# A change to a kernel

A Trainium2 kernel in Tile. Each change is traced through the code before it is run; then its result is given, and at the end why.

## The inputs

From the reference program:

~~~python
D_MODEL = 1024
BATCH = 1
SEQ = 256
DEPTH = 2
HEAD_DIM = 64
N_HEADS_A = 8
N_KV_A = 2
HPG_A = N_HEADS_A // N_KV_A
N_HEADS_B = 8
N_HEADS = N_HEADS_A + N_HEADS_B
WIDTH_A = N_HEADS_A * HEAD_DIM
WIDTH_B = N_HEADS_B * HEAD_DIM
MIX_WIDTH = WIDTH_A + WIDTH_B
KV_A = N_KV_A * HEAD_DIM
IN_SPLITS = (WIDTH_A, KV_A, KV_A, KV_A, KV_A, KV_A, KV_A, N_HEADS_A * 3, WIDTH_B, WIDTH_B, WIDTH_B)
IN_WIDTH = sum(IN_SPLITS)
CMP_LEN = 32
CMP_STRIDE = 16
CMP_HIDDEN = 256
SEL_BLOCK = 64
SEL_TOPK = 16
WIN_A = 512
NSA_QBLOCK = 64
DIL_PAIRS = ((128, 1), (512, 4), (2048, 16))
N_BUCKETS = 32
MAX_DISTANCE = 2048
D_FF = 2816
N_EXPERTS = 8
TOP_K = 2
D_FF_EXPERT = 3584
MOE_CHUNK = 256
RMS_EPS = 1e-6
NEG = -1e30
SCALE = HEAD_DIM ** -0.5
kernel_name = 'hymba_nsa_dilated_moe_trunk'
_drawn_inputs = setup_inputs
def setup_inputs(seed: int = 0) -> dict:
    key = jax.random.key(seed)
    k = jax.random.split(key, 24)
    n_dense = (DEPTH + 1) // 2
    n_moe = DEPTH // 2
    def nrm(kk, shape, scale):
        return jax.random.normal(kk, shape, jnp.float32) * scale
    def gain(kk, shape):
        return 1.0 + 0.02 * jax.random.normal(kk, shape, jnp.float32)
    return {
        'x': nrm(k[0], (BATCH, SEQ, D_MODEL), 1.0),
        'rel_bias': nrm(k[1], (N_BUCKETS, N_HEADS), 0.5),
        'attn_norm': gain(k[2], (DEPTH, D_MODEL)),
        'w_in': nrm(k[3], (DEPTH, D_MODEL, IN_WIDTH), D_MODEL ** -0.5),
        'nsa_q_norm': gain(k[4], (DEPTH, HEAD_DIM)),
        'nsa_k_norm': gain(k[5], (DEPTH, 3, HEAD_DIM)),
        'cmp_pos': nrm(k[6], (DEPTH, 2, CMP_LEN, HEAD_DIM), 0.1),
        'cmp_w1': nrm(k[7], (DEPTH, 2, CMP_LEN * HEAD_DIM, CMP_HIDDEN), (CMP_LEN * HEAD_DIM) ** -0.5),
        'cmp_b1': nrm(k[8], (DEPTH, 2, CMP_HIDDEN), 0.01),
        'cmp_w2': nrm(k[9], (DEPTH, 2, CMP_HIDDEN, HEAD_DIM), CMP_HIDDEN ** -0.5),
        'dil_q_norm': gain(k[10], (DEPTH, HEAD_DIM)),
        'dil_k_norm': gain(k[11], (DEPTH, HEAD_DIM)),
        'out_norm': gain(k[12], (DEPTH, MIX_WIDTH)),
        'w_out': nrm(k[13], (DEPTH, MIX_WIDTH, D_MODEL), MIX_WIDTH ** -0.5),
        'ffn_norm': gain(k[14], (DEPTH, D_MODEL)),
        'ffn_w_gate': nrm(k[15], (n_dense, D_MODEL, D_FF), D_MODEL ** -0.5),
        'ffn_w_up': nrm(k[16], (n_dense, D_MODEL, D_FF), D_MODEL ** -0.5),
        'ffn_w_down': nrm(k[17], (n_dense, D_FF, D_MODEL), D_FF ** -0.5),
        'router_w': nrm(k[18], (n_moe, D_MODEL, N_EXPERTS), D_MODEL ** -0.5),
        'exp_w_gate': nrm(k[19], (n_moe, N_EXPERTS, D_MODEL, D_FF_EXPERT), D_MODEL ** -0.5),
        'exp_w_up': nrm(k[20], (n_moe, N_EXPERTS, D_MODEL, D_FF_EXPERT), D_MODEL ** -0.5),
        'exp_w_down': nrm(k[21], (n_moe, N_EXPERTS, D_FF_EXPERT, D_MODEL), D_FF_EXPERT ** -0.5),
    }
def setup_inputs(seed=0):
    import zlib
    import numpy as np
    out = dict(_drawn_inputs(seed))
    spreads = {}
    factors = {'nsa_k_norm': 3.559, 'cmp_b1': 3.361, 'dil_q_norm': 2.712, 'dil_k_norm': 3.335}
    for name, (base, spread) in spreads.items():
        noise = np.random.default_rng([zlib.crc32(name.encode()), seed]).standard_normal(out[name].shape)
        drawn = base * np.exp(spread * noise) if base else spread * noise
        out[name] = jnp.asarray(drawn.astype(out[name].dtype))
    for name, factor in factors.items():
        out[name] = (out[name] * factor).astype(out[name].dtype)
    return out
~~~

## The kernel

This version passes the check below. Parts that the changes do not touch are left out, as marked.

~~~python
import math
from contextlib import ExitStack
import numpy as np
import concourse.bass as bass
import concourse.tile as tile
from concourse import mybir
from concourse._compat import with_exitstack
F32 = mybir.dt.float32
F32R = mybir.dt.float32r
BF16 = mybir.dt.bfloat16
I32 = mybir.dt.int32
U32 = mybir.dt.uint32
AF = mybir.ActivationFunctionType
ALU = mybir.AluOpType
AX = mybir.AxisListType
PSUM = bass.MemoryType.PSUM
DRAM = bass.MemoryType.DRAM
S = 256
NT = 2
D = 1024
KD = 8
# ... lines 22 to 25 left out
NE = 8
# ... lines 27 to 30 left out
W_A = 1304
GELU_C = math.sqrt(2.0 / math.pi)
C_ID, C_TRI, C_IOTA, C_BDM, C_VALID, C_END = 0, 128, 256, 386, 394, 396
R_AN, R_FN, R_ON, R_POS, R_B1, R_END = 0, 16, 32, 48, 112, 120
W1_AFTER = 0
MM, TR, ACC = 3, 2, 2
COMPRESS_FIRST = False
# ... lines 38 to 44 stand in the diff
        self.nc, self.specs, self.plain = nc, specs, plain
        self.raw_pool, self.part_pool = raw_pool, part_pool
        self.n_raw, self.n_part = n_raw, n_part
        self.raw = {}
        self.spare = {}
        self.ready = []
        self.loaded = self.used = 0
    def load(self, upto):
        while self.loaded < min(upto, len(self.specs)):
            src, nk, w = self.specs[self.loaded]
            if self.loaded in self.spare:
                t = self.raw_pool.tile([128, 2048], F32, name="raw", tag=self.spare[self.loaded])
            else:
                t = self.raw_pool.tile([128, 2048], F32, name="raw", tag="raw", bufs=self.n_raw)
# ... lines 59 to 61 left out
    def take_raw(self, i):
        self.load(i + 1)
        _, nk, w = self.specs[i]
        return self.raw.pop(i)[:, :nk * w].rearrange("p (k w) -> p k w", w=w)
    def next_raw(self):
        while self.used in self.plain:
            self.used += 1
        raw = self.take_raw(self.used)
        _, nk, w = self.specs[self.used]
# ... lines 71 to 75 left out
    def take(self):
        raw, nk, w = self.next_raw()
        out = []
        step = max(1, 1024 // w // 2 * 2)
        for k in range(0, nk, step):
            m = min(step, nk - k)
            src = raw[:, k:k + m, :].rearrange("p k w -> p (k w)")
            hi = self.part_pool.tile([128, 1024], F32R, name="whi", tag="whi", bufs=self.n_part)
            lo = self.part_pool.tile([128, 1024], F32R, name="wlo", tag="wlo", bufs=self.n_part)
            self.parts(src, hi[:, :m * w], lo[:, :m * w])
            out += [(hi[:, i * w:(i + 1) * w], lo[:, i * w:(i + 1) * w]) for i in range(m)]
        return out
class Flow:
# ... lines 89 to 93 left out
    def hi(self):
        ws = self.ws
        if ws.used < len(ws.specs):
            raw, nk, w = ws.next_raw()
            src = raw.rearrange("p k w -> p (k w)")
            hi = self.pool.tile([128, 2048], F32R, name="whi", tag="ehi", bufs=N_HI)
            ws.nc.scalar.activation(hi, src, AF.Copy)
            self.his.append((src, hi, nk, w))
# ... lines 102 to 109 left out
    def take(self):
        return self.full.pop(0)
@with_exitstack
def trunk_kernel(ctx: ExitStack, tc: tile.TileContext, T: dict, out: bass.AP):
    nc = tc.nc
    pe, act, dve, pool, sp = nc.tensor, nc.scalar, nc.vector, nc.gpsimd, nc.sync
    const = ctx.enter_context(tc.tile_pool(name="const", bufs=1))
    main = ctx.enter_context(tc.tile_pool(name="main", bufs=1))
    ps = ctx.enter_context(tc.tile_pool(name="ps", bufs=2, space=PSUM))
    dram = ctx.enter_context(tc.tile_pool(name="dram", bufs=1, space=DRAM))
    def bank(tag, bufs, name):
        return ps.tile([128, 512], F32, name=name, tag=tag, bufs=bufs)
    def mm_bank(name):
        return bank("mm", MM, name)
    def tr_bank(name):
        return bank("tr", TR, name)
    def cmp_bank(name):
        return bank("cmp", 1, name)
# ... lines 128 to 140 left out
    for l in range(L):
        w = T["w_in"][l]
        for c0, cw in A_CHUNKS:
            cols(w, 0, 4, c0, cw)
            cols(w, 4, 4, c0, cw)
        for i, (c0, cw) in enumerate(B_CHUNKS):
# ... lines 147 to 158 left out
        if l % 2 == 0:
# ... lines 160 to 163 left out
            for c0 in (0, 512):
                for k0 in range(0, KFF, 4):
                    cols(T["ffn_w_down"][l // 2], k0, min(4, KFF - k0), c0, 512)
        else:
            seq = [(e, c) for e in range(NE) for c in range(len(MOE_CHUNKS))]
            first = len(specs)
            for i in range(len(seq) + 1):
# ... lines 171 to 173 left out
                        cols(w, 0, 4, c * 512, 512)
                        cols(w, 4, 4, c * 512, 512)
                if i > 0:
                    pe_, pc = seq[i - 1]
                    for r0 in (0, 2):
# ... lines 179 to 185 stand in the diff
    sp.dma_start(out=vec0, in_=T["attn_norm"].rearrange("l (k p) -> (l k) p", p=128))
    cc = const.tile([128, C_END], F32, name="cc")
    sp.dma_start(out=cc, in_=T["c_pack"])
    for c in range(2):
        for t in range(NT):
            f = slice(c * 512, (c + 1) * 512)
            sp.dma_start(out=h[t][:, f], in_=T["x"][0, t * 128:(t + 1) * 128, f])
# ... lines 193 to 196 left out
    iota = cc[:, C_IOTA:C_IOTA + NE]
    slot = cc[:, C_IOTA + 1:C_IOTA + 129]
# ... lines 199 to 208 left out
    def column(row, n=1):
        first = R_FN if row >= R_FN else R_AN
        return vectors[first][:, row - first:row - first + n]
    def gain(row, l, k):
        return column(row + l * KD + k)
    def late_constants():
        vec1 = const.tile([R_END - R_FN, 128], F32, name="vec1")
        for row, end, v in ((R_FN, R_ON, T["ffn_norm"].rearrange("l (k p) -> (l k) p", p=128)),
                            (R_ON, R_POS, T["out_norm"].rearrange("l (k p) -> (l k) p", p=128)),
                            (R_POS, R_B1, T["cmp_pos"].rearrange("l v (q r) d -> (l v q) (r d)", r=2)),
                            (R_B1, R_END, T["cmp_b1"].rearrange("l v (u p) -> (l v u) p", p=128))):
# ... lines 220 to 235 left out
        hg = const.tile([128, 12], F32, name="hg")
# ... lines 237 to 242 left out
    before = const.tile([128, 128], BF16, name="before")
# ... lines 244 to 254 left out
        sp.dma_start(out=scr, in_=rv)
# ... lines 256 to 262 left out
        for _ in range(3):
# ... lines 264 to 277 left out
    def split_psum(hi, lo, src, scale=None):
        if scale is None:
            act.activation(hi, src, AF.Copy)
            dve.tensor_tensor(out=lo, in0=src, in1=hi.bitcast(F32), op=ALU.subtract)
        else:
            act.activation(hi, src, AF.Copy, scale=scale)
            dve.scalar_tensor_tensor(out=lo, in0=src, scalar=scale, in1=hi.bitcast(F32),
                                     op0=ALU.mult, op1=ALU.subtract)
# ... lines 286 to 298 left out
    def turn_h(c0, cw, ht):
        for k in range(c0 // 128, (c0 + cw) // 128, 2):
# ... lines 301 to 305 left out
            dst = ht[:, k:k + 2, :].rearrange("p k t -> p (k t)")
# ... lines 307 to 310 left out
    def residual(c0, cw, y, scale=None):
# ... lines 312 to 318 left out
        hi = main.tile([128, KD, S], F32R, name="uhi", tag="uhi")
        lo = main.tile([128, KD, S], F32R, name="ulo", tag="ulo")
# ... lines 321 to 328 left out
    def product3(dst, xh, xl, wh, wl, first, last):
        pe.matmul(dst, xh, wh, start=first, stop=False)
        pe.matmul(dst, xl, wh, start=False, stop=False)
        pe.matmul(dst, xh, wl, start=False, stop=last)
    def dense(dst, hi, lo, cw):
        for half in range(2):
# ... lines 335 to 338 left out
    def attention(l, apool, hi, lo, following):
# ... lines 340 to 350 left out
        sp.dma_start(out=tb, in_=bass.AP(tensor=a0.tensor, offset=8 * 512 + 128, ap=[[1, 128], [512, 8], [1, 256]]))
        def back_to_front(tbl, hd, x0, n, step=1):
            last = tbl.shape[-1] - 1 - x0
            return tbl[:, hd, last:(last - n * step if last >= n * step else None):-step]
        rs = row_rstd(h, D, "h")
        qv = main.tile([128, 2, NT, 512], F32, name="qv", tag="x7")
        qa, vb = qv[:, 0], qv[:, 1]
        pa = main.tile([128, NT, W_A - 512], F32, name="pa", tag="x6")
        pb = main.tile([128, NT, 1024], F32, name="pb", tag="x5")
        def project(c0, cw, off=0):
            dst = [mm_bank("pj") for _ in range(NT)]
# ... lines 362 to 366 left out
        def head_rstd(src, n, name, scale=None):
            ss = apool.tile([128, NT, n], F32, name="hss", tag="hss_" + name)
            for t in range(NT):
                sq = apool.tile([128, 512], F32, name="sq", tag="sq", bufs=SQ)
                for i, v in enumerate(src[t]):
                    w = v.shape[-1]
                    act.activation(sq[:, i * w:(i + 1) * w], v, AF.Square,
                                   scale=1.0 if scale is None else scale[:, t:t + 1])
                dve.tensor_reduce(out=ss[:, t, :], in_=sq[:, :n * HD].rearrange("p (n d) -> p n d", d=HD),
                                  axis=AX.X, op=ALU.add)
# ... lines 377 to 380 left out
        def norm_heads(dst, pj, c0, name, paired=False):
            r = head_rstd([[dst[t]] for t in range(NT)], 8, name, rs)
            for t in range(NT):
                o = pj[:, t, c0:c0 + 512]
                if paired:
                    dve.tensor_tensor(out=o.rearrange("p (i g d) -> p g i d", g=2, d=HD),
                                      in0=dst[t].rearrange("p (g i d) -> p g i d", g=2, d=HD),
                                      in1=r[:, t, :].rearrange("p (g i) -> p g i", g=2).unsqueeze(3)
                                      .to_broadcast([128, 2, 4, HD]), op=ALU.mult)
                else:
                    dve.tensor_tensor(out=o.rearrange("p (i d) -> p i d", d=HD),
                                      in0=dst[t].rearrange("p (i d) -> p i d", d=HD),
                                      in1=r[:, t, :].unsqueeze(2).to_broadcast([128, 8, HD]), op=ALU.mult)
        def norm_keys():
            k = [[pa[:, t, 256:384], pa[:, t, 512:640]] for t in range(NT)]
            r = head_rstd(k, 4, "ka")
            for t in range(NT):
                for i in range(2):
# ... lines 399 to 405 stand in the diff
                for j in range(m):
# ... lines 407 to 417 stand in the diff
            nj = t + 1
            def front(u, k):
                b = banks[k % len(banks)]("sc")
                ns = apool.tile([128, 512], F32, name="ns", tag="ns", bufs=2)
                mn = apool.tile([128, 4], F32, name="mn", tag="mn", bufs=3)
                scores(b, u)
                for i, (hd, _, _, den) in enumerate(u):
                    c = slice(i * J, (i + 1) * J)
                    dve.tensor_tensor_reduce(ns[:, c], b[:, c], back_to_front(tbl[hd // 4], hd % 4, x0, J), 1.0, 3.0e38,
                                             ALU.add, ALU.min, mn[:, i:i + 1])
                    act.activation(ns[:, c], ns[:, c], AF.Exp, bias=mn[:, i:i + 1], scale=-1.0,
# ... lines 429 to 445 left out
            for k, u in enumerate(units):
                _, ns = front(u, k)
# ... lines 448 to 450 left out
        def combine(o, den, t, br):
# ... lines 452 to 459 left out
            dst = oa[:, t, :]
            if br != 1:
                dst = main.tile([128, 512], F32, name="part", tag="junk")
# ... lines 463 to 473 left out
        def compress(kv):
# ... lines 475 to 477 left out
            for v in range(2):
                for g in range(2):
                    x = b[:, 2 * v + g, 0:120].rearrange("p (n q) -> p q n", q=8)
                    pos = column(R_POS + l * 32 + v * 16, 16)
# ... lines 482 to 501 left out
            x, y, th, ge = [gelu[:, i] for i in range(4)]
# ... lines 503 to 539 left out
        def compressed(t, qh, ql, kct, bd):
# ... lines 541 to 546 left out
            x0 = 31 + 128 * (1 - t)
            for g in range(2):
                c = slice(g * 4, g * 4 + 4)
                dve.tensor_tensor(out=cs[:, c, :], in0=b[:, :, g, 0:NCMP],
                                  in1=back_to_front(ta[g], slice(0, 4), x0, NCMP, 16), op=ALU.add)
            mn = apool.tile([128, 8], F32, name="cmn", tag="cmn")
            dve.tensor_reduce(out=mn, in_=cs, axis=AX.X, op=ALU.min)
            dve.tensor_tensor(out=cs, in0=cs, in1=mn.unsqueeze(2).to_broadcast([128, 8, NCMP]), op=ALU.subtract)
            act.activation(cp[t][:, :, 0:NCMP], cs, AF.Exp, scale=-1.0)
            den = apool.tile([128, 8], F32, name="cden", tag="cden")
            dve.tensor_reduce(out=den, in_=cp[t][:, :, 0:NCMP], axis=AX.X, op=ALU.add)
            b = tr_bank("cpT")
            pe.transpose(b[:, 0:128], cp[t].rearrange("p i n -> p (i n)"), ident)
            ct = apool.tile([128, 128], F32, name="ct", tag="ct")
            act.activation(ct, b[:, 0:128], AF.Copy)
            o = acc_bank("oc")
            pe.matmul(o, ct, bd.rearrange("p i d -> p (i d)"), start=True, stop=True)
# ... lines 564 to 576 stand in the diff
            act.activation(e3, pa[:, :, 768:792], AF.Exp, scale=-1.0)
            dve.tensor_scalar(out=e3, in0=e3, scalar1=1.0, scalar2=None, op0=ALU.add)
            dve.reciprocal(out=g3.rearrange("p t i b -> p t (i b)"), in_=e3)
            for t in range(NT):
                J = 128 * (t + 1)
                o = [acc_bank(f"o{br}") for br in range(2)]
                den = [apool.tile([128, 8], F32, name=f"den{br}", tag="den", bufs=4) for br in range(2)]
# ... lines 584 to 593 stand in the diff
                branch(units, t, scores, pa, ta, BANKS_A)
                for br in range(2):
                    combine(o[br], den[br], t, br + 1)
            if not COMPRESS_FIRST:
                bd, kct = compress(kv)
# ... lines 599 to 607 stand in the diff
                n = 4 // (t + 1)
                o = acc_bank("o")
                den = apool.tile([128, 8], F32, name="den", tag="den", bufs=4)
# ... lines 611 to 618 stand in the diff
                branch(units, t, scores, vb, (tb[:, 0:4], tb[:, 4:8]), BANKS_B)
                rd = apool.tile([128, 8], F32, name="rd", tag="rd", bufs=2)
                dve.reciprocal(out=rd, in_=den)
                dve.tensor_tensor(out=ob[:, t, :].rearrange("p (i d) -> p i d", d=HD),
                                  in0=o.rearrange("p (i d) -> p i d", d=HD),
                                  in1=rd.unsqueeze(2).to_broadcast([128, 8, HD]), op=ALU.mult)
        def w_out(oh, ol, scale, banks, after=None):
            for c in range(2):
                w = ws.take()
                for g0, cw in column_groups(c, after is not None):
                    y = out_banks(banks[c], cw)
                    g = slice(g0, g0 + cw)
# ... lines 631 to 653 left out
        nxt, after = following()
        w_out(pob[:, 0:4], pob[:, 4:8], rb, (mm_bank, acc_bank), after)
        return nxt
    def ffn(l, hi, lo):
        rs = row_rstd(h, D, "h")
# ... lines 659 to 670 left out
        for i, (c0, cw) in enumerate(FFN_CHUNKS):
            gh = main.tile([128, 2, NT, 512], F32, name="gh", tag=("x0", "x7")[i % 2])
            sg, hc = gh[:, 0], gh[:, 1]
# ... lines 674 to 679 left out
            for t in range(NT):
                dve.scalar_tensor_tensor(out=hc[:, t, :cw], in0=ub[t][:, :cw], scalar=rs[:, t:t + 1],
                                         in1=sg[:, t, :cw], op0=ALU.mult, op1=ALU.mult)
            turn(c0, cw, hc)
        hi, lo = parts()
        for c, bank in enumerate((mm_bank, acc_bank)):
            y = [bank("y") for _ in range(NT)]
            for k in range(KFF):
                if k % 4 == 0:
                    w = ws.take()
                for t in range(NT):
                    s = slice(t * 128, (t + 1) * 128)
                    product3(y[t], th[k // 8][:, k % 8, s], tl[k // 8][:, k % 8, s], *w[k % 4], k == 0, k == KFF - 1)
# ... lines 693 to 699 stand in the diff
        one = [mpool.tile([128, NT, NE], F32, name=f"one{i}") for i in range(2)]
        sel = mpool.tile([128, NT, NE], BF16, name="sel")
# ... lines 702 to 713 stand in the diff
            return v.unsqueeze(2).to_broadcast([128, NT, NE])
        ss = main.tile([128, NT], F32, name="ss", tag="ss_h", bufs=2)
        rs = main.tile([128, NT], F32, name="y_h", tag="rs_y_h", bufs=2)
        def squares():
            for t in range(NT):
                junk = main.tile([128, D], BF16, name="junk", tag="junk")
                act.activation(junk, h[t], AF.Square, accum_out=ss[:, t:t + 1])
        def rstd_steps():
            ms = main.tile([128, NT], F32, name="ms_h", tag="rs_m_h", bufs=2)
            w = main.tile([128, NT], F32, name="w_h", tag="rs_w_h")
            ish = main.tile([128, NT], I32, name="i_h", tag="rs_i_h")
            yield dve.tensor_scalar(out=ms, in0=ss, scalar1=1.0 / D, scalar2=EPS, op0=ALU.mult, op1=ALU.add)
            yield dve.tensor_single_scalar(out=ish, in_=ms.bitcast(I32), scalar=1, op=ALU.logical_shift_right)
            yield dve.tensor_scalar(out=rs.bitcast(I32), in0=ish, scalar1=-1.0, scalar2=float(0x5f3759df),
                                    op0=ALU.mult, op1=ALU.add)
            for _ in range(3):
# ... lines 730 to 752 stand in the diff
            dve.tensor_tensor(out=x[:, :, 1, :], in0=b.rearrange("p (k t) -> p k t", k=4),
                              in1=x[:, :, 0, :].bitcast(F32), op=ALU.subtract)
        def rstd_of(e):
            so = held[e][0]
            b = tr_bank("rl")
            for t in range(NT):
# ... lines 759 to 765 stand in the diff
            b = tr_bank("pl")
            for t in range(NT):
                pe.transpose(b[:, t * 128:(t + 1) * 128], so[:, t, :], ident)
            for t in range(NT):
                pe.matmul(b[:, 256:257], so[:, t, :], gte[:, t, e:e + 1], start=(t == 0), stop=(t == NT - 1))
            st = mpool.tile([128, S], F32R, name="st", tag="st", bufs=3)
            act.activation(st, b[:, 0:256], AF.Copy)
            gs = mpool.tile([128, 1], F32, name="gs", tag="gs", bufs=2)
            dve.tensor_copy(gs, b[:, 256:257])
            return st, gs
        def by_number(e, many, fewer):
            with tc.If(held[e][3] > 64) as cond:
                many()
# ... lines 779 to 801 stand in the diff
            b = tr_bank("eT")
# ... lines 803 to 812 stand in the diff
                f = slice(n * 512, (n + 1) * 512)
                if lower:
                    dve.scalar_tensor_tensor(out=yhl[:, 1, f], in0=y[n], scalar=gs, in1=yhl[:, 0, f].bitcast(F32),
                                             op0=ALU.mult, op1=ALU.subtract)
                else:
                    act.activation(yhl[:, 0, f], y[n], AF.Copy, scale=gs)
        def scatter(c, t, first, pair):
            f = slice(c * 512, (c + 1) * 512)
            b = tr_bank("scat")
            for i, (st, yhl) in enumerate(pair):
                for j in range(2):
                    pe.matmul(b, st[:, t * 128:(t + 1) * 128], yhl[:, j, f], start=(i + j == 0), stop=(i + 1 == len(pair) and j == 1))
            return t, f, first, b
        def gain_of(t, f, first, b):
            dve.tensor_tensor(out=acc[t][:, f], in0=(h if first else acc)[t][:, f], in1=b, op=ALU.add)
        last = len(MOE_CHUNKS) - 1
        seq = [(e, c) for e in range(NE) for c in range(len(MOE_CHUNKS))]
        left, pair = [], []
        flow = Flow(ws, mpool, DEEP)
        def router():
            rstd = rstd_steps()
            squares()
            for t in range(NT):
                dve.max(out=mx[:, t, :], in_=lb[t])
# ... lines 837 to 842 stand in the diff
            dve.tensor_tensor(out=sel, in0=one[0], in1=one[1], op=ALU.add)
            next(rstd)
            next(rstd)
            rb = tr_bank("rk")
            pe.matmul(rb[:, 0:NE], before, sel[:, 0, :], start=True, stop=True)
            pe.matmul(rb[:, NE:2 * NE], ones, sel[:, 0, :], start=True, stop=False)
            pe.matmul(rb[:, NE:2 * NE], before, sel[:, 1, :], start=False, stop=True)
            cb = tr_bank("count")
            for t in range(NT):
                pe.matmul(cb[:, 0:NE], ones, sel[:, t, :], start=(t == 0), stop=(t == NT - 1))
            dve.scalar_tensor_tensor(out=pos, in0=rb[:, 0:2 * NE].rearrange("p (t e) -> p t e", t=NT), scalar=1.0,
# ... lines 854 to 875 stand in the diff
                                  op=ALU.add)
            rstd_of(0)
            dve.tensor_tensor(out=gt[:, 1, :], in0=mx[:, :, 1], in1=mx[:, :, 0], op=ALU.subtract)
            dve.tensor_tensor(out=gt[:, 1, :], in0=gt[:, 1, :], in1=rs, op=ALU.mult)
            flow.lo()
            act.activation(gt[:, 1, :], gt[:, 1, :], AF.Exp)
            flow.hi()
        def gates():
            dve.tensor_scalar(out=gt[:, 0, :], in0=gt[:, 1, :], scalar1=1.0, scalar2=None, op0=ALU.add)
            dve.reciprocal(out=gt[:, 0, :], in_=gt[:, 0, :])
            dve.tensor_tensor(out=gt[:, 1, :], in0=gt[:, 1, :], in1=gt[:, 0, :], op=ALU.mult)
            for i in range(2):
                dve.tensor_tensor(out=one[i], in0=one[i], in1=per_expert(gt[:, i, :]), op=ALU.mult)
            dve.tensor_tensor(out=gte, in0=one[0], in1=one[1], op=ALU.add)
        with tc.manual_schedule():
            pool.memset(again[:, 0:64], 0.0)
# ... lines 892 to 918 stand in the diff
                if prev:
                    pe_, pc, ht = prev
                    if pc == 0:
                        y = [acc_bank("ey") for _ in range(2)]
                    down(pe_, pc, ht, y, 0)
                    flow.hi()
                    flow.lo()
                    final = step == seq[-1]
                    if final:
# ... lines 928 to 936 stand in the diff
                    elif step:
                        ht, b = turn(e, sg)
                        upper(ht, b)
                    flow.hi()
# ... lines 941 to 952 stand in the diff
                        if pe_ % 2 or pe_ == NE - 2:
                            left.extend((n, t, pe_ == 1, pair) for n in range(2) for t in range(NT))
                            pair = []
                elif step:
                    ht, b = turn(e, sg)
                    upper(ht, b)
                    lower(ht, b)
                if step:
                    prev = e, c, ht
                    if (e, c) == (0, 0):
                        gates()
                    if (e, c) == (0, 2):
# ... lines 965 to 975 stand in the diff
            for n in range(2):
                for t in range(NT):
                    f = slice(n * 512, (n + 1) * 512)
# ... lines 979 to 987 stand in the diff
        keep = dram.tile([128, 2 * NT, NE], F32, name="keep")
        sp.dma_start(out=keep, in_=pg.rearrange("p a t e -> p (a t) e"))
        def piece(src, nk, w):
            t = main.tile([128, 2048], F32, name="raw", tag="raw", bufs=N_RAW).rearrange("p (k w) -> p k w", w=w)
            sp.dma_start(out=t, in_=src.rearrange("e (k p) f -> p (e k) f", p=128))
            return t
        with tc.For_i(0, NE, 1) as e:
# ... lines 995 to 1001 stand in the diff
            for i in range(2):
                for t in range(NT):
                    pe.matmul(b[:, i:i + 1], so[:, t, :], c[:, NT + t, :] if i == 0 else rs[:, t:t + 1],
                              start=(t == 0), stop=(t == NT - 1))
            gs = mpool.tile([128, 2], F32, name="bgs", tag="rl", bufs=2)
            dve.tensor_copy(gs, b[:, 0:2])
            x = main.tile([128, KD, 128], F32, name="bx", tag="uhi")
# ... lines 1009 to 1017 stand in the diff
                gu = []
                for w in ("exp_w_gate", "exp_w_up"):
                    b = mm_bank("bgu")
                    for half in range(2):
                        wt = piece(T[w][l // 2, es, half * 512:(half + 1) * 512, f], 4, 512)
                        for kk in range(4):
                            k = half * 4 + kk
                            pe.matmul(b, x[:, k, :], wt[:, kk, :], start=(k == 0), stop=(k == KD - 1))
                    gu.append(b)
                sg = mpool.tile([128, 512], F32, name="bsg", tag="esg")
                act.activation(sg, gu[0], AF.Silu, scale=gs[:, 1:2])
                hc = sg
                dve.scalar_tensor_tensor(out=hc, in0=gu[1], scalar=gs[:, 1:2], in1=sg, op0=ALU.mult, op1=ALU.mult)
# ... lines 1031 to 1033 left out
                ht = mpool.tile([128, 512], F32, name="bht", tag="eth")
# ... lines 1035 to 1048 left out
            for m in range(2):
                f = slice(m * 512, (m + 1) * 512)
                ys = mpool.tile([128, 512], F32, name="bys", tag="esg")
                act.activation(ys, y[m], AF.Copy, scale=gs[:, 0:1])
                for t in range(NT):
                    b = tr_bank("bs")
                    pe.matmul(b, st[:, t * 128:(t + 1) * 128], ys, start=True, stop=True)
                    dve.tensor_tensor(out=acc[t][:, f], in0=acc[t][:, f], in1=b, op=ALU.add)
    hi, lo = parts()
    for c in range(2):
        lift(R_AN, 0, c * 512, 512, hi, lo)
    hg, qg, relb, w2, wr = late_constants()
    for l in range(L):
        def to_ffn():
            hi, lo = parts()
# ... lines 1064 to 1088 stand in the diff
            nxt = attention(l, apool, hi, lo, to_moe if l % 2 else to_ffn)
        if l % 2 == 0:
            hi, lo = ffn(l, *nxt)
        else:
            parts_scope.close()
            with tc.tile_pool(name=f"moe{l}", bufs=1) as mpool:
                moe(l, mpool, *nxt)
def _constants():
# ... lines 1097 to 1105 left out
    scaled = np.log(np.maximum(dist, 1).astype(np.float32) / np.float32(16)) / np.float32(math.log(2048 / 16))
# ... lines 1107 to 1141 left out
~~~

## The check

Each version is built for the chip and then run in the instruction-level simulator with its race detector on. The run must end, and the outputs must be finite and agree with the reference within bounds. A version can fail by a data race, a semaphore race, a deadlock, NaN or inf, wrong values, a read of memory that it has not written, or a refusal by the build. The simulator fills memory that was never written with NaN and refuses most reads of bytes that still belong to an earlier tile. Tile gives a tile its slot at its first write; tiles of one tag take their slots in the order in which the code first writes them, while other ready work may be reordered; a deadlock over slots is found when the kernel is built.

## Change 1, to the kernel above

~~~diff
--- before.py
+++ after.py
@@ -38,7 +38,7 @@
 SQ = 2
 PER = 1
 N_RAW, N_PART = 4, 5
-DEEP = N_RAW + 5
+DEEP = N_RAW + 4
 N_HI, N_LO = 4, 3
 class Weights:
     def __init__(self, nc, specs, plain, raw_pool, part_pool, n_raw, n_part):
@@ -179,7 +179,7 @@
                         rows(T["exp_w_down"][l // 2, pe_], pc * 4 + r0, 2)
     parts_scope = ExitStack()
     ws = Weights(nc, specs, plain, main, parts_scope.enter_context(tc.tile_pool(name="parts", bufs=1)), N_RAW, N_PART)
-    later = ("x6", "x5", "x3", "x7", "x4")
+    later = ("x6", "x5", "x3", "x7")
     ws.spare = {i: later[(i - first) % DEEP - N_RAW] for i in range(first, len(specs)) if (i - first) % DEEP >= N_RAW}
     h = [main.tile([128, D], F32, name=f"h{t}") for t in range(NT)]
     vec0 = const.tile([R_FN, 128], F32, name="vec0")
@@ -399,7 +399,7 @@
                     v = k[t][i].rearrange("p (n d) -> p n d", d=HD)
                     dve.tensor_tensor(out=v, in0=v, in1=r[:, t, 2 * i:2 * i + 2].unsqueeze(2)
                                       .to_broadcast([128, 2, HD]), op=ALU.mult)
-        def heads_t(dst, pj, c0, n, scale):
+        def heads_t(dst, pj, c0, n, scale, apart=False):
             for i in range(0, n, 2):
                 m = min(2, n - i)
                 b = tr_bank("ht")
@@ -407,11 +407,14 @@
                     for t in range(NT):
                         c = c0 + (i + j) * 128
                         pe.transpose(b[:, j * S + t * 128:j * S + (t + 1) * 128], pj[:, t, c:c + 128], ident)
-                if isinstance(dst, tuple):
-                    hi, lo = [d[:, i:i + m, :].rearrange("p i t -> p (i t)") for d in dst]
-                    split_psum(hi, lo, b[:, :m * S], scale)
-                else:
-                    act.activation(dst[:, i:i + m, :].rearrange("p i t -> p (i t)"), b[:, :m * S], AF.Copy, scale=scale)
+                for p, r in ((slice(0, 64), 0), (slice(64, 128), 1)) if apart else ((slice(0, 128), None),):
+                    def part(d):
+                        d = d if r is None else d[:, r]
+                        return d[p, i:i + m, :].rearrange("p i t -> p (i t)")
+                    if isinstance(dst, tuple):
+                        split_psum(part(dst[0]), part(dst[1]), b[p, :m * S], scale[p])
+                    else:
+                        act.activation(part(dst), b[p, :m * S], AF.Copy, scale=scale[p])
         def branch(units, t, scores, vpj, tbl, banks):
             J = 128 * (t + 1)
             x0 = 128 * (1 - t)
@@ -564,13 +567,14 @@
             combine(o, den, t, 0)
         def group_a(dq):
             q = main.tile([128, 2, 4, S], F32R, name="qta", tag="x2")
-            k = apool.tile([128, 2, 2, S], F32R, name="kta")
+            k = apool.tile([128, 2, 2, 2, S], F32R, name="kta")
+            pool.memset(k.bitcast(F32), 0.0)
             qh, ql, kh, kl = q[:, 0], q[:, 1], k[:, 0], k[:, 1]
             norm_heads(dq, qa, 0, "qa", paired=True)
             norm_keys()
             heads_t((qh, ql), qa, 0, 4, qg[:, l:l + 1])
-            heads_t((kh[:, 0:1], kl[:, 0:1]), pa, 256, 1, hg[:, 3 + l * 3:4 + l * 3])
-            heads_t((kh[:, 1:2], kl[:, 1:2]), pa, 512, 1, hg[:, 4 + l * 3:5 + l * 3])
+            heads_t((kh[:, :, 0:1], kl[:, :, 0:1]), pa, 256, 1, hg[:, 3 + l * 3:4 + l * 3], True)
+            heads_t((kh[:, :, 1:2], kl[:, :, 1:2]), pa, 512, 1, hg[:, 4 + l * 3:5 + l * 3], True)
             if COMPRESS_FIRST:
                 bd, kct = compress(kv)
             e3 = apool.tile([128, NT, 24], F32, name="e3")
@@ -584,10 +588,9 @@
                 def scores(b, u):
                     for i in range(0, len(u), 2):
                         g, qi = divmod(u[i][0], 4)
-                        p = slice(g * 64, g * 64 + 64)
                         c = slice(t * 128, (t + 1) * 128)
-                        product3(b[:, i * J:(i + 2) * J].rearrange("p (b j) -> p b j", b=2), qh[p, qi, c], ql[p, qi, c],
-                                 kh[p, :, 0:J], kl[p, :, 0:J], True, True)
+                        product3(b[:, i * J:(i + 2) * J].rearrange("p (b j) -> p b j", b=2), qh[:, qi, c], ql[:, qi, c],
+                                 kh[:, g, :, 0:J], kl[:, g, :, 0:J], True, True)
                 n = 2 // (t + 1)
                 units = [[(g * 4 + u * n + i, (384, 640)[br] + g * HD, o[br], den[br])
                           for i in range(n) for br in range(2)] for u in range(4 // n) for g in range(2)]
@@ -599,9 +602,10 @@
             for t in range(NT):
                 compressed(t, qh, ql, kct, bd)
         def group_b(ob):
-            qkt = main.tile([128, 8, S], F32, name="qktb", tag="x4")
-            qt, kt = qkt[:, 0:4], qkt[:, 4:8]
-            heads_t(kt, pb, 512, 4, hg[:, 10 + l:11 + l])
+            qt = main.tile([128, 4, S], F32, name="qtb", tag="x4")
+            kt = main.tile([128, 2, 4, S], F32, name="ktb", tag="x2")
+            pool.memset(kt, 0.0)
+            heads_t(kt, pb, 512, 4, hg[:, 10 + l:11 + l], True)
             heads_t(qt, pb, 0, 4, qg[:, 8 + l:9 + l])
             for t in range(NT):
                 J = 128 * (t + 1)
@@ -611,8 +615,7 @@
                 def scores(b, u):
                     for i, (hd, _, _, _) in enumerate(u):
                         qi, r = divmod(hd, 2)
-                        p = slice(r * 64, r * 64 + 64)
-                        pe.matmul(b[:, i * J:(i + 1) * J], qt[p, qi, t * 128:(t + 1) * 128], kt[p, qi, 0:J],
+                        pe.matmul(b[:, i * J:(i + 1) * J], qt[:, qi, t * 128:(t + 1) * 128], kt[:, r, qi, 0:J],
                                   start=True, stop=True)
                 units = [[(2 * (u * n + i) + r, (2 * (u * n + i) + r) * HD, o, den) for i in range(n)]
                          for u in range(4 // n) for r in range(2)]
@@ -693,7 +696,7 @@
             residual(c * 512, 512, y)
             lift(R_AN, l + 1, c * 512, 512, hi, lo)
         return hi, lo
-    def moe(l, mpool, lb, hg, scale_rest):
+    def moe(l, mpool, lb, hg, rest):
         mx = mpool.tile([128, NT, 8], F32, name="mx")
         ix = mpool.tile([128, NT, 8], U32, name="ix")
         fx = mpool.tile([128, NT, 8], F32, name="fx")
@@ -702,12 +705,13 @@
         pos = mpool.tile([128, NT, NE], F32, name="pos")
         few = mpool.tile([128, NE], F32, name="few")
         number = mpool.tile([128, NE], I32, name="number")
+        small = mpool.tile([128, NE], I32, name="small")
         most = mpool.tile([128, 1], F32, name="most")
         flag = mpool.tile([128, 1], I32, name="flag")
         both = mpool.tile([128, 128], F32, name="both")
         gt = mpool.tile([128, 2, NT], F32, name="gt")
         gte = mpool.tile([128, NT, NE], F32, name="gte")
-        acc = [mpool.tile([128, D], F32, name=f"acc{t}") for t in range(NT)]
+        acc = h
         again = tri
         ie = iota.unsqueeze(1).to_broadcast([128, NT, NE])
         def per_expert(v):
@@ -730,23 +734,28 @@
                 yield dve.tensor_tensor(out=w, in0=rs, in1=rs, op=ALU.mult)
                 yield dve.scalar_tensor_tensor(out=w, in0=w, scalar=-0.5, in1=ms, op0=ALU.mult, op1=ALU.mult)
                 yield dve.scalar_tensor_tensor(out=rs, in0=w, scalar=1.5, in1=rs, op0=ALU.add, op1=ALU.mult)
-        def slots(e):
-            so = mpool.tile([128, NT, 128], F32, name="so", tag="so", bufs=2)
-            own = so[:, 0, :]
-            dve.scalar_tensor_tensor(out=own, in0=again, scalar=few[:, e:e + 1], in1=slot, op0=ALU.mult, op1=ALU.add)
-            for t in reversed(range(NT)):
-                dve.tensor_scalar(out=so[:, t, :], in0=own, scalar1=pos[:, t, e:e + 1], scalar2=None,
-                                  op0=ALU.is_equal)
-            x = main.tile([128, KD, 2, 128], F32R, name="xe", tag=("ulo", "uhi")[e % 2])
-            held[e] = [so, x]
-        def gather(e, k):
-            so, x = held[e][:2]
-            b = tr_bank("ga")
-            for j in range(4):
-                f = slice((k + j) * 128, (k + j + 1) * 128)
+        def slots(es):
+            n = len(es)
+            so = mpool.tile([128, NT, 2, 128], F32R, name="so", tag="so")
+            for i, e in enumerate(es):
+                own = so[:, 0, i, :]
+                dve.scalar_tensor_tensor(out=own, in0=again, scalar=few[:, e:e + 1], in1=slot, op0=ALU.mult, op1=ALU.add)
+                for t in reversed(range(NT)):
+                    dve.tensor_scalar(out=so[:, t, i, :], in0=own.bitcast(F32), scalar1=pos[:, t, e:e + 1], scalar2=None,
+                                      op0=ALU.is_equal)
+                x = main.tile([128, KD, 2, 128], F32R, name="xe", tag=("ulo", "uhi", "x4")[e % 3])
+                held[e] = [so[:, :, i, :].bitcast(F32), x]
+            return so[:, :, 0:n, :], [held[e][1] for e in es]
+        def gather(pair_, k):
+            so, xs = pair_
+            n = len(xs)
+            b = tr_bank("ga").rearrange("p (i e t) -> p i e t", i=2, e=2)
+            f = slice(k * 128, (k + 1) * 128)
+            for i in range(2):
                 for t in range(NT):
-                    pe.matmul(b[:, j * 128:(j + 1) * 128], hg[:, t, f], so[:, t, :], start=(t == 0), stop=(t == NT - 1))
-            return x[:, k:k + 4], b
+                    pe.matmul(b[:, i, 0:n, :], hg[i][:, t, f], so[:, t], start=(t == 0), stop=(t == NT - 1))
+            for i, x in enumerate(xs):
+                act.activation(x[:, k], b[:, :, i, :], AF.Copy)
         def upper(x, b):
             act.activation(x[:, :, 0, :], b.rearrange("p (k t) -> p k t", k=4), AF.Copy)
         def lower(x, b):
@@ -759,7 +768,8 @@
                 pe.matmul(b[:, 0:1], so[:, t, :], rs[:, t:t + 1], start=(t == 0), stop=(t == NT - 1))
             rl = mpool.tile([128, 1], F32, name="rl", tag="rl", bufs=2)
             dve.tensor_copy(rl, b[:, 0:1])
-            held[e] += rl, pe.value_load(number[0:1, e:e + 1], min_val=0, max_val=S)
+            held[e] += (rl, pe.value_load(number[0:1, e:e + 1], min_val=0, max_val=S),
+                        pe.value_load(small[0:1, e:e + 1], min_val=0, max_val=1))
         held = {}
         def place(e):
             so = held[e][0]
@@ -779,23 +789,24 @@
             with cond.Else():
                 fewer()
         HI, LO, MIX = slice(0, 128), slice(128, 256), slice(64, 192)
-        def terms(e, x, mix, steps):
+        def terms(e, x, steps, part=None):
             x = x.rearrange("p k i t -> p k (i t)")
             def many():
                 for b, k, wh, wl, first, last in steps:
                     product3(b, x[:, k, HI], x[:, k, LO], wh, wl, first, last)
-            def few():
+            def fewer():
                 for b, k, wh, wl, first, last in steps:
+                    b = b if part is None else part
                     pe.matmul(b, x[:, k, MIX], wh, start=first, stop=False)
                     pe.matmul(b, x[:, k, MIX], wl, start=False, stop=last)
-            if mix:
-                by_number(e, many, few)
-            else:
-                many()
-        def up(e, x, b, half, mix):
-            terms(e, x, mix, [(b, k, wh, wl, k == 0, k == KD - 1) for k, (wh, wl) in enumerate(flow.take(), half * 4)])
+            by_number(e, many, fewer)
+        def up(e, x, b, half, part=None):
+            terms(e, x, [(b, k, wh, wl, k == 0, k == KD - 1) for k, (wh, wl) in enumerate(flow.take(), half * 4)], part)
+        def whole(e, b, part):
+            with tc.If(held[e][4] > 0):
+                pe.matmul(b, both, part, start=True, stop=True)
         def down(e, c, ht, y, half):
-            terms(e, ht, True, [(y[n], half * 2 + i, wh[:, n * 512:(n + 1) * 512], wl[:, n * 512:(n + 1) * 512],
+            terms(e, ht, [(y[n], half * 2 + i, wh[:, n * 512:(n + 1) * 512], wl[:, n * 512:(n + 1) * 512],
                                  c + half + i == 0, c == len(MOE_CHUNKS) - 1 and half + i == 2)
                                 for i, (wh, wl) in enumerate(flow.take()) for n in range(2)])
         def turn(e, hc):
@@ -803,10 +814,10 @@
             def many():
                 for f in range(4):
                     pe.transpose(b[:, f * 128:(f + 1) * 128], hc[:, f * 128:(f + 1) * 128], ident)
-            def few():
+            def fewer():
                 for f in range(4):
                     pe.matmul(b[:, f * 128:(f + 1) * 128], hc[:, f * 128:(f + 1) * 128], both, start=True, stop=True)
-            by_number(e, many, few)
+            by_number(e, many, fewer)
             return mpool.tile([128, 4, 2, 128], F32R, name="eth", tag="eth"), b
         def weigh(gs, y, yhl, lower):
             for n in range(2):
@@ -837,6 +848,7 @@
             for t in range(NT):
                 dve.max_index(out=ix[:, t, :], in_max=mx[:, t, :], in_values=lb[t])
             flow.hi()
+            flow.hi()
             dve.tensor_copy(fx, ix)
             for i in range(2):
                 dve.tensor_tensor(out=one[i], in0=ie, in1=per_expert(fx[:, :, i]), op=ALU.is_equal)
@@ -854,22 +866,21 @@
                                      in1=sel, op0=ALU.add, op1=ALU.mult)
             dve.tensor_scalar(out=few, in0=cb[:, 0:NE], scalar1=64.0, scalar2=None, op0=ALU.is_le)
             next(rstd)
-            slots(0)
-            x0 = gather(0, 0)
-            flow.hi()
-            upper(*x0)
-            scale_rest()
-            x1 = gather(0, 4)
-            upper(*x1)
+            dve.tensor_copy(number, cb[:, 0:NE])
+            dve.tensor_copy(small, few)
+            dve.tensor_reduce(out=most, in_=cb[:, 0:NE], axis=AX.X, op=ALU.max)
+            first_ = slots([0])
+            for k in range(4):
+                gather(first_, k)
+            next(rest)
             flow.hi()
             flow.lo()
-            lower(*x0)
+            next(rest)
+            for k in range(4, KD):
+                gather(first_, k)
             for _ in rstd:
                 pass
-            lower(*x1)
-            dve.tensor_copy(number, cb[:, 0:NE])
             flow.lo()
-            dve.tensor_reduce(out=most, in_=cb[:, 0:NE], axis=AX.X, op=ALU.max)
             dve.tensor_scalar(out=flag, in0=most, scalar1=-128.0, scalar2=0.0, op0=ALU.add, op1=ALU.max)
             for i in range(2):
                 dve.tensor_tensor(out=both[:, i * 64:(i + 1) * 64], in0=ident[:, 0:64], in1=ident[:, 64:128],
@@ -892,27 +903,31 @@
             pool.memset(again[:, 64:128], -64.0)
             prev = None
             router()
+            gp = cmp_bank("gp")
+            dve.memset(gp, 0.0)
             for step in seq + [None]:
                 e, c = step or (NE, 0)
                 if step:
-                    _, x, rl, _ = held[e]
-                    b = mm_bank("eg")
-                    up(e, x, b, 0, False)
+                    _, x, rl, _, _ = held[e]
+                    g = mm_bank("eg")
+                    up(e, x, g, 0, gp)
                     flow.hi()
                     flow.lo()
-                    up(e, x, b, 1, False)
+                    up(e, x, g, 1, gp)
                     sg = mpool.tile([128, 512], F32, name="esg", tag="esg")
-                    act.activation(sg, b, AF.Silu, scale=rl)
+                    act.activation(sg, gp, AF.Copy)
                     add = scatter(*left.pop(0)) if left else None
                     flow.hi()
                     flow.lo()
                     if add:
                         gain_of(*add)
                     b = mm_bank("eu")
-                    up(e, x, b, 0, True)
+                    up(e, x, b, 0)
+                    whole(e, g, sg)
+                    act.activation(sg, g, AF.Silu, scale=rl)
                     flow.hi()
                     flow.lo()
-                    up(e, x, b, 1, True)
+                    up(e, x, b, 1)
                     dve.scalar_tensor_tensor(out=sg, in0=b, scalar=rl, in1=sg, op0=ALU.mult, op1=ALU.mult)
                     flow.hi()
                     flow.lo()
@@ -928,9 +943,9 @@
                         nxt, b = turn(e, sg)
                         upper(nxt, b)
                         lower(nxt, b)
-                    g = None
-                    if step and e + 1 < NE and c in (3, 4):
-                        g = gather(e + 1, (c - 3) * 4)
+                    if step and e % 2 == 0 and c >= 3:
+                        for k in range((c - 3) * 2, (c - 2) * 2):
+                            gather(coming, k)
                     down(pe_, pc, ht, y, 1)
                     if final:
                         ht = nxt
@@ -941,12 +956,9 @@
                     flow.lo()
                     if step and not final:
                         lower(ht, b)
-                    if g:
-                        upper(*g)
-                        lower(*g)
                     if pc == last:
                         st, gs = pair[-1]
-                        yhl = main.tile([128, 2, D], F32R, name="yhl", tag=f"x{1 + pe_ % 2}")
+                        yhl = (mpool if pe_ % 2 else main).tile([128, 2, D], F32R, name="yhl", tag="x1")
                         weigh(gs, y, yhl, False)
                         weigh(gs, y, yhl, True)
                         pair[-1] = st, yhl
@@ -965,11 +977,10 @@
                         over = nc.values_load(flag[0:1, 0:1], min_val=0, max_val=128)
                     if c == 1:
                         pair.append(place(e))
-                    if e + 1 < NE:
-                        if c == 2:
-                            slots(e + 1)
-                        if c == 5:
-                            rstd_of(e + 1)
+                    if c == 2 and e % 2 == 0:
+                        coming = slots([i for i in (e + 1, e + 2) if i < NE])
+                    if c == 5 and e + 1 < NE:
+                        rstd_of(e + 1)
             while left:
                 gain_of(*scatter(*left.pop(0)))
         def store():
@@ -979,9 +990,9 @@
                     sp.dma_start(out=out[0, t * 128:(t + 1) * 128, f], in_=acc[t][:, f])
         store()
         with tc.If(over > 0):
-            beyond(l, mpool, acc, pos, gte, rs)
+            beyond(l, mpool, acc, hg, pos, gte, rs)
             store()
-    def beyond(l, mpool, acc, pos, gte, rs):
+    def beyond(l, mpool, acc, hg, pos, gte, rs):
         pg = mpool.tile([128, 2, NT, NE], F32, name="pg")
         dve.tensor_scalar(out=pg[:, 0], in0=pos, scalar1=-128.0, scalar2=None, op0=ALU.add)
         dve.tensor_copy(pg[:, 1], gte)
@@ -995,7 +1006,7 @@
             es = bass.ds(e, 1)
             c = mpool.tile([128, 2 * NT, 1], F32, name="bc", tag="bc")
             sp.dma_start(out=c, in_=keep[:, :, es])
-            so = mpool.tile([128, NT, 128], F32, name="bso", tag="so", bufs=2)
+            so = mpool.tile([128, NT, 128], F32, name="bso", tag="so")
             for t in range(NT):
                 dve.tensor_scalar(out=so[:, t, :], in0=slot, scalar1=c[:, t, :], scalar2=None, op0=ALU.is_equal)
             b = tr_bank("bq")
@@ -1009,9 +1020,11 @@
             for k in range(KD):
                 b = tr_bank("bg")
                 f = slice(k * 128, (k + 1) * 128)
-                for t in range(NT):
-                    pe.matmul(b[:, 0:128], h[t][:, f], so[:, t, :], start=(t == 0), stop=(t == NT - 1))
-                act.activation(x[:, k, :], b[:, 0:128], AF.Copy, scale=gain(R_FN, l, k))
+                for i in range(2):
+                    for t in range(NT):
+                        pe.matmul(b[:, 0:128], hg[i][:, t, f].bitcast(F32), so[:, t, :], start=(i + t == 0),
+                                  stop=(i + t == NT))
+                act.activation(x[:, k, :], b[:, 0:128], AF.Copy)
             y = [acc_bank("by") for _ in range(2)]
             for n in range(len(MOE_CHUNKS)):
                 f = slice(n * 512, (n + 1) * 512)
@@ -1064,25 +1077,34 @@
             return (hi, lo), lambda c0, cw: lift(R_FN, l, c0, cw, hi, lo)
         def to_moe():
             ht = main.tile([128, KD, S], F32, name="ht", tag="uhi")
-            row = main.tile([128, D], F32, name="row", tag="x1")
+            row = main.tile([128, 2, D], F32, name="row", tag="x1")
             v = T["ffn_norm"][l]
-            sp.dma_start(out=row, in_=bass.AP(tensor=v.tensor, offset=v.offset, ap=[[0, 128], [1, D]]))
-            rows_g = main.tile([128, NT, D], F32, name="hg_rows", tag="x0")
+            sp.dma_start(out=row[:, 0], in_=bass.AP(tensor=v.tensor, offset=v.offset, ap=[[0, 128], [1, D]]))
+            hh = main.tile([128, NT, D], F32R, name="hgh", tag="x0")
+            hl = main.tile([128, NT, D], F32R, name="hgl", tag="x2")
             wg = const.tile([128, KD, NE], F32, name="wg")
             dve.tensor_tensor(out=wg, in0=wr, in1=column(R_FN + l * KD, KD).unsqueeze(2).to_broadcast([128, KD, NE]),
                               op=ALU.mult)
             lb = [bank("lg")[:, 0:NE] for bank in (cmp_bank, mm_bank)]
-            def scale_rows(f):
+            def scaled(f):
+                w = f.stop - f.start
                 for t in range(NT):
-                    dve.tensor_tensor(out=rows_g[:, t, f], in0=h[t][:, f], in1=row[:, f], op=ALU.mult)
+                    dve.tensor_tensor(out=row[:, 1, t * w:(t + 1) * w], in0=h[t][:, f], in1=row[:, 0, f], op=ALU.mult)
+                for t in range(NT):
+                    act.activation(hh[:, t, f], row[:, 1, t * w:(t + 1) * w], AF.Copy)
+                yield
+                for t in range(NT):
+                    dve.tensor_tensor(out=hl[:, t, f], in0=row[:, 1, t * w:(t + 1) * w], in1=hh[:, t, f].bitcast(F32),
+                                      op=ALU.subtract)
+                yield
             def after(c0, cw):
                 turn_h(c0, cw, ht)
                 for k in range(c0 // 128, (c0 + cw) // 128):
                     for t in range(NT):
                         pe.matmul(lb[t], ht[:, k, t * 128:(t + 1) * 128], wg[:, k, :], start=(k == 0), stop=(k == KD - 1))
                 if c0 + cw <= 512:
-                    scale_rows(slice(c0, c0 + cw))
-            return (lb, rows_g, lambda: scale_rows(slice(512, D))), after
+                    list(scaled(slice(c0, c0 + cw)))
+            return (lb, (hh, hl), scaled(slice(512, D))), after
         with tc.tile_pool(name=f"attn{l}", bufs=1) as apool:
             if l == 0:
                 bias_rows(apool)
~~~

### Trace

1. Hunks in order.
 - `DEEP` goes 9 to 8 and `later` loses "x4".
 - `heads_t` gains `apart`, which splits 128 partitions into two 64-row writes.
 - `kta` doubles to [128,2,2,2,256] with a memset, and the score matmuls use all 128 rows.
 - `qktb` becomes `qtb` (x4) and `ktb` (x2).
 - `moe`: `small` is added, `acc = h`, `slots`/`gather` work on pairs in F32R, and `so` has one slot.
 - `terms` always branches. `gp` (tag cmp) and `whole` are new, and `yhl` alternates between main and `mpool` under x1.
 - `beyond` gathers from `hg`; `to_moe` makes hi/lo rows in x0 and x2.

2. Raw ring. `(i - first) % 8 - 4` gives 0..3 against four names in `later`, so every index is legal. Tag x4 is free for `xe`, which is 8*2*128*4 = 8 KiB, the size of a raw tile.

3. `heads_t` for keys of group A. `kh[:, :, 0:1]` has shape [128,2,1,256]. `d[:, r]` gives [128,1,256], and `d[p, 0:1, :]` with p = 64:128 flattens to [64,256]. `b[p, :256]` and `scale[p]` start at the same partition 64, so the DVE operands share a quadrant. The first trip writes rows 0:64 of plane 0, the second rows 64:128 of plane 1. Do zero rows exist elsewhere? `pool.memset(k.bitcast(F32), 0.0)` covers the whole tile first, and it is SBUF, which GpSimd may write. Partition half r holds KV head g = r, so `kh[:, g, :, 0:J]` times a full-height `qh[:, qi, c]` leaves only head g's 64 products. The shapes [128,2,J] match `b=2`.

4. Is an F32R matmul legal on bytes that a memset wrote as F32? Zero is exact in either format. The Trainium skill does not say that the build checks the producer's dtype, so a residual risk stays here.

5. Group B. `ktb` is 2*4*256*4 = 8 KiB, the size of `qta` in the same tag x2. All reads of `qta` stand inside `group_a`; the calling lines are left out, but either order leaves the two lifetimes apart. `kt[:, r, qi, 0:J]` pairs with `divmod(hd, 2)`. It is plain F32 throughout.

6. Space. `apool` grows 4 KiB for `kta`. `mpool` loses 8 KiB of `acc` and gains 8 KiB of `yhl` plus 32 bytes; two 1 KiB `so` slots become one of 2 KiB. Main tags x0, x1, x2 and x4 already hold 8 KiB tiles. The `apool` total cannot be formed from printed lines.

7. Router order. `few`, then `number`, `small` and `most` come from `cb` before any gather. This frees the "count" bank before `tr_bank("ga")`; TR = 2 therefore cannot be exhausted. `rstd_of(0)` loads `number` and `small` afterwards, and `rs` is finished by `for _ in rstd`. The hi calls total four and the lo calls three, as in the removed order.

8. `gather` for n = 1: bank as [2,2,128]; i = 0 writes columns 0:128 and i = 1 columns 256:384. The second group's start clears bits over the whole bank. As the skill's PSUM page states, `first_mm` clears bits, not data, and group 0 is already complete, so nothing is lost. ACT reads `b[:, :, 0, :]`, only written columns. For n = 2 all 512 columns are written. One-hot selection keeps hi and lo exact. Does k = 4..7 read rows not yet made? Both `next(rest)` calls precede it: the first does the products and hi, the second lo.

9. Slot lives. `slots` runs at (0,2) for experts 1,2; (2,2) for 3,4; (4,2) for 5,6; (6,2) for 7. The last readers of `so` for 1,2 are `rstd_of(2)` at (1,5) and `place(2)` at (2,1), just before (2,2). The `xe` tags by e%3: at e = 2 the writes go to ulo (expert 0 done) and uhi (expert 1 done) while expert 2 uses x4. At e = 4, x4 and ulo are written while uhi is in use; at e = 6, uhi is written while ulo is in use. Gathers at c = 3,4,5,6 take k pairs 0-1, 2-3, 4-5, 6-7: all eight.

10. Gate projection. When few, `fewer` puts MIX partials in `gp`; `act.activation(sg, gp, AF.Copy)` reads it, and `whole` runs `both` over `sg` into `g` with start=True. When many, `g` is written by `product3`, and `whole` is skipped since `small` is 0. `few` is `<= 64` and the branch tests `> 64`, so exactly one writes `g`. The unread path of `gp` holds the memset zeros or an old partial, both finite. MIX takes hi columns 64:128 and lo columns 0:64, both carrying tokens 1..64 when `few` is 1, and `both` adds the halves.

11. Ordering of `gp`: if expert 0 takes `many`, does ACT's copy still follow `dve.memset(gp, 0.0)`? The PE writer in the other branch is not executed. An `If` is scheduled as one unit and Tile generates the waits of its contents; the printed lines do not show where the wait on the memset lands. This is the subtlest ordering, open but without a demonstrated fault. `cmp_bank` has one slot, and `lb[0]` has its last reader, `max_index`, before the memset.

12. `held[e]` now has five entries: `[so, x]` plus `rl`, number, small; `_, x, rl, _, _` matches, with index 3 for number and 4 for small.

13. `acc = h`. Every reader of the old h must precede the first `gain_of`: `squares` and `scaled` run in `router`; `beyond` now reads `hg` and drops the gain, already multiplied into `row[:, 1]`. Its group uses start at i+t = 0 and stop at i+t = 2 = NT, one closed group of four matmuls. The residual add in place is elementwise, so `h` as both input and output is sound.

14. `yhl`: expert 0 in main x1, after `row` (last read by `rest`); expert 1 in `mpool` x1. The four `left` entries drain one per step over expert 2's chunks, before expert 2's `yhl` at its last chunk. Expert 6 forms its own pair, and 7 writes the other slot. No printed line gives the slots of `hl` in x2 and `hh` in x0 to another tile during the MoE part. Lines around `w_out` that could use x2 are left out.

15. Weighing: indices, shapes, slot lives and arithmetic all close. The riskiest new access is ACT's unconditional read of `gp`, made finite by `dve.memset(gp, 0.0)` and ordered by Tile's generated waits. Remaining doubts are that ordering, the F32 memset under F32R reads, and 4 KiB more in `apool`. The forecast is that the version passes.

Verdict before the run: it passes the check (chance of passing: 72 in 100).

### Result

The version passed the check. It also gave the right result on a Trainium2 chip.

## Why change 1 passed

A near version deadlocked:

~~~text
DeadlockException: Deadlock detected!
Tile raw_4892 (needed by I-4893, InstDMACopy from kernel.py::59) is waiting for a slot of tag 'raw' (without tag= or offset=, a tile's tag is its name) of pool 'main' (bufs=4); all of that tag's slots are held by raw_4773, raw_4775, raw_4777, raw_4779.
Tile gp_4793 (needed by I-4794, InstMemset from kernel.py::904) is waiting for a slot of tag 'cmp' of pool 'ps' (bufs=1); all of that tag's slots are held by lg_4601.
If the tiles on a line above must be live at the same time, raise bufs= for their tag or give some of them another tag.
  line 1156, in kernel: with _tile.TileContext(nc) as tc:
~~~

From that version to this one (the hunks that bear on the fault; 8 others are left out):

~~~diff
--- before.py
+++ after.py
@@ -901,8 +902,8 @@
             pool.memset(again[:, 0:64], 0.0)
             pool.memset(again[:, 64:128], -64.0)
+            prev = None
+            router()
             gp = cmp_bank("gp")
             dve.memset(gp, 0.0)
-            prev = None
-            router()
             for step in seq + [None]:
                 e, c = step or (NE, 0)
~~~

The near version broke at the single `cmp` slot. `cmp_bank` is `bank("cmp", 1, name)`, and `to_moe` already puts `lb[0]` there as `lg`. Inside `router()`, the DVE reads `lb` through `dve.max` and `dve.max_index`; only then is that bank free for `gp`.

This version calls `router()` first and writes `gp = cmp_bank("gp")` and `dve.memset(gp, 0.0)` after it. The memset is the tile's first write, so the slot is claimed when `lg` has no reader left.

The near version had the same two lines before `router()`. Its message names the wait: `gp_4793`, needed by `InstMemset`, waits for tag `cmp` (bufs=1), held by `lg_4601`. Both the memset and `lg`'s readers are DVE work under `tc.manual_schedule()`; the memset came first and waited for readers behind it. That the schedule keeps the written order there is an inference that the message supports.

The `raw` line is likely a consequence: `raw_4892` waits on four raw tiles whose consumers stand in the stalled stream; the message does not name those consumers. The deciding rule is slot-at-first-write, from the check, combined with the code's one-slot tag and the written DVE order under `tc.manual_schedule()`.

The trace in hindsight. The forecast was right. Step 11 decided it: "`lb[0]` has its last reader, `max_index`, before the memset" is the exact order that the near version lacked. Step 13 is false in one place: "`squares` and `scaled` run in `router`". Only columns 512 to 1023 of `scaled` run there; the first 512 run through `list(scaled(...))` in `after`, still before the first `gain_of`.

The result settles step 4's F32 memset under F32R reads, step 6's 4 KiB in `apool`, and, for the inputs run, step 11's `gp` ordering. The step 5 order of the groups and any other x2 users around `w_out` in step 14 rested on left-out lines.

To carry over. When a new tile takes a one-slot PSUM tag inside a manual schedule, find the tag's previous tile and check that its last reader is written before the new tile's first write, above all when both are on the same engine.
